# A change to a kernel

A Trainium2 kernel in raw Bass. Each change is traced through the code before it is run; then its result is given, and at the end why.

## The inputs

From the reference program:

~~~python
D_MODEL = 1024
BATCH = 1
SEQ = 256
DEPTH = 2
N_A_LAYERS = DEPTH // 2
N_B_LAYERS = DEPTH - N_A_LAYERS
D_FF = 2816
FFN_HALF = 0.5
EPS = 1e-6
MEM_TOKENS = 256
MEM_HEADS = 4
MEM_HEAD_DIM = 64
MEM_WIDTH = MEM_HEADS * MEM_HEAD_DIM
MIX_WIDTH = D_MODEL - MEM_WIDTH
CONV_CH = MIX_WIDTH
CONV_WIDTH = 3
MLA_HEADS = 6
QK_NOPE_DIM = 128
QK_ROPE_DIM = 64
QK_HEAD_DIM = QK_NOPE_DIM + QK_ROPE_DIM
V_HEAD_DIM = 128
Q_LORA_RANK = 384
KV_LORA_RANK = 256
ROPE_THETA = 10000.0
Q_BLOCK = 128
MEM_LEN = 256
D_RG = 1024
RG_BLOCKS = 4
RG_BLOCK = D_RG // RG_BLOCKS
RG_C = 8.0
CONV_W = 4
D_ML = 1024
ML_HEADS = 4
ML_HEAD_DIM = D_ML // ML_HEADS
ML_CHUNK = 128
D_XA = 1024
XA_HEADS = 4
XA_HEAD_DIM = D_XA // XA_HEADS
N_BRANCH = 3
N_IN = 2 * D_RG + 2 * D_ML + 2 * ML_HEADS + D_XA + N_BRANCH * D_MODEL
D_FF_2 = 3584
N_EXPERTS = 8
TOP_K = 2
MOE_BLOCK = 128
N_DENSE = (DEPTH + 1) // 2
N_MOE = DEPTH // 2
_drawn_inputs = setup_inputs
def setup_inputs(seed=0):
    out = dict(first_inputs(seed))
    for name, value in second_inputs(seed + 1).items():
        if name != "x":
            out[name + "_2"] = value
    return out
def setup_inputs(seed=0):
    import zlib
    import numpy as np
    out = dict(_drawn_inputs(seed))
    spreads = {}
    factors = {'mem_norm_g': 8.0,
     'g_mem_q': 8.0,
     'g_mem_k': 8.0,
     'g_q_lora': 8.0,
     'g_q_nope': 8.0,
     'g_q_rope': 8.0,
     'kv_norm_g': 6.234,
     'g_ckv': 7.4,
     'g_k_nope': 8.0,
     'g_k_rope': 8.0,
     'conv_rg_b_2': 182.032,
     'rg_b_a_2': 200.0,
     'rg_b_x_2': 200.0,
     'conv_ml_b_2': 11.475,
     'ml_b_i_2': 64.0,
     'ml_norm_g_2': 23.34,
     'mem_norm_g_2': 8.0,
     'b_merge_2': 3.699,
     'router_b_2': 39.36,
     'conv_rg_w_2': 22.352,
     'rg_w_a_2': 64.0,
     'rg_w_x_2': 64.0,
     'rg_lambda_2': 64.0,
     'norm_ffn_g_2': 8.0,
     'w_br_rg_2': 8.0}
    for name, (base, spread) in spreads.items():
        noise = np.random.default_rng([zlib.crc32(name.encode()), seed]).standard_normal(out[name].shape)
        drawn = base * np.exp(spread * noise) if base else spread * noise
        out[name] = jnp.asarray(drawn.astype(out[name].dtype))
    for name, factor in factors.items():
        out[name] = (out[name] * factor).astype(out[name].dtype)
    return out
~~~

## The kernel

This version passes the check below. Parts that the changes do not touch are left out, as marked.

~~~python
from contextlib import ExitStack
import numpy as np
import concourse.bass as bass
from concourse import mybir
F32 = mybir.dt.float32
F32R = mybir.dt.float32r
I32 = mybir.dt.int32
ACT = mybir.ActivationFunctionType
ALU = mybir.AluOpType
AXX = mybir.AxisListType.X
PARTS = 128
TOK = 256
TT = TOK // PARTS
D = 1024
KT = D // PARTS
# ... lines 16 to 23 left out
D_FF, D_FF2 = 2816, 3584
# ... lines 25 to 36 left out
def unit_plan():
    plan = []
    ffn = 3 * (D_FF // 256)
    plan += [("memkv0", 2), ("ffn00", ffn), ("conv_in", 10), ("out0", 4), ("ffn01", ffn)]
    plan += [("dkv", 1), ("kr", 1), ("uk", 1), ("uv", 1), ("memkv1", 2), ("ffn10", ffn),
             ("mla_in", 3), ("uq", 2), ("out1", 4), ("ffn11", ffn)]
    for l in range(2):
        plan += [(f"kv{l}", 8), (f"mu{l}", 4), (f"xq{l}", 4), (f"ax{l}", 4), (f"gx{l}", 4),
                 (f"wq{l}", 1), (f"wk{l}", 1), (f"wv{l}", 1), (f"ay{l}", 4), (f"mo{l}", 4),
                 (f"wa{l}", 1), (f"brx{l}", 4), (f"wx{l}", 1), (f"gr{l}", 4), (f"gm{l}", 4),
                 (f"brr{l}", 4), (f"brm{l}", 4), (f"wo{l}", 4)]
        if l == 0:
            plan += [("ffn2", 3 * (D_FF2 // 256))]
    total = sum(n for _, n in plan)
    plan += [("pad", -total % BODY)]
    start, at = {}, 0
    for name, n in plan:
        start[name] = at
        at += n
    return plan, start, at
PLAN, START, DENSE_UNITS = unit_plan()
# ... lines 58 to 64 stand in the diff
            ("brx", 0, 1), ("wx", 0, 1), ("brx", 1, 3), ("gr", 0, 4), ("gm", 0, 4), ("brm", 0, 4), ("brr", 0, 4),
            ("wo", 0, 4)]
    return [(f"{name}{l}", first, n) for name, first, n in runs]
def unit_order():
    out = []
    for name, n in PLAN:
        if name == "conv_in":
            out += [(name, 0, 1), ("memkv0", 0, 2), (name, 1, n - 1)]
        elif name == "mla_in":
            out += [("dkv", 0, 1), ("kr", 0, 1), (name, 0, 3), ("memkv1", 0, 2), ("uk", 0, 1), ("kv0", 0, 1), ("uv", 0, 1),
                    ("kv0", 1, 1), ("uq", 0, 1), ("kv0", 2, 1), ("uq", 1, 1), ("kv0", 3, 2)]
        elif name[:2] == "kv":
            out += layer_order(int(name[2]))
        elif name[:3] in ("ffn", "out"):
            out.append((name, 0, n))
    return out
RUNS = unit_order()
AT = {name: [] for name, n in PLAN}
STREAM, UNIT_OF = [], []
for name, first, n in RUNS:
    for j in range(first, first + n):
# ... lines 86 to 92 left out
def rotates(name):
    return name.rstrip("01") in ("memkv", "conv_in", "out", "dkv", "kr", "mla_in", "kv", "xq", "gx", "ax", "ay", "gr",
                                 "mu", "brx", "brr", "mo", "gm", "brm", "wo")
# ... lines 96 to 164 left out
    def add(self, name, n):
        self[name] = self.get(name, 0) + n
        return self[name]
    def now(self, name):
        return self.get(name, 0)
def two_blocks(nc, stream, experts, params, consts, positions, x_in, mem1, mem2, out):
    mem2_in = mem2
    ctx = ExitStack()
    with ctx:
        def sb(name, shape, dt=F32):
            return ctx.enter_context(nc.sbuf_tensor(name, shape, dt))
        def sem(name):
            return ctx.enter_context(nc.semaphore(name))
# ... lines 178 to 209 left out
        def page(i, tiles=KT, width=TOK):
            return page_of[i][:, 0:tiles * width].rearrange("p (k t) -> p k t", k=tiles)
        def padded(i, tiles, pad):
            return page_of[i][:, 0:tiles * (TOK + pad)].rearrange("p (k t) -> p k t", k=tiles)
# ... lines 214 to 256 left out
        normed = sem("normed")
# ... lines 258 to 296 left out
        lg_ready = sem("lg_ready")
        lge_ready = sem("lge_ready")
        sel_ready = sem("sel_ready")
        pos_done = sem("pos_done")
        cnt_ready = sem("cnt_ready")
        pick_ready = sem("pick_ready")
        gather_done = sem("gather_done")
        xs_ready = sem("xs_ready")
        gt_done = sem("gt_done")
        gt_ready = sem("gt_ready")
        ht_done = sem("ht_done")
        ht_hi_ready = sem("ht_hi_ready")
        ht_ready = sem("ht_ready")
        moe_hi = sem("moe_hi")
        moe_lo = sem("moe_lo")
        xs_hi_ready = sem("xs_hi_ready")
        ye_hi_ready = sem("ye_hi_ready")
        ye_ready = sem("ye_ready")
        sc_out = sem("sc_out")
        moe_x = sem("moe_x")
# ... lines 317 to 322 stand in the diff
        ml_split = sem("ml_split")
        final_ready = sem("final_ready")
        stored = sem("stored")
        block = ctx.enter_context(nc.Block())
        def wait(eng, s, value):
            if type(value) is int and value <= 0:
                return
            eng.wait_ge(s, value)
        class Steps:
            def __init__(self, eng, s):
                self.eng, self.s, self.n = eng, s, 0
            def did(self, ins):
                ins.then_inc(self.s, 1)
                self.n = self.n + 1
            def wait(self):
                wait(self.eng, self.s, self.n)
        def wait_read(eng, p):
            eng.wait_ge(bank_read[p % 3], p // 3 + 1)
        def ffn_banks(u0):
            last = (SLOT[u0] - 1) % 3
# ... lines 343 to 364 left out
            return a[64 * (h % 2):64 * (h % 2) + 64, h // 2, :]
        mem_raw, mem_n = page(3), (page(5), page(9))
        rs_x, rs_m, rs_xx = rs[:, 4 * TOK:5 * TOK], rs[:, 3 * TOK:4 * TOK], rs[:, 5 * TOK:6 * TOK]
        mem_k, mem_v, mem_q = page(10)[:, 4:6, :], page(10)[:, 6:8, :], page(11)[:, 6:8, :]
        gate_c, conv_u, conv_y = page(6, CT), padded(7, CT, 2), page(8, CT)
        k_nope, k_rot, k_rope = page(8)[:, 0:6, :], page(8)[:, 6:7, :], page(8)[:, 7:8, :]
        v_mla = tokens(11, MLA_HEADS * VHD)
        angle = page(10)
        sin_t, cos_t = angle[:, 1, :], angle[:, 2, :]
        c_kv, c_q, q_nope = page(7)[:, 0:2, :], page(7)[:, 2:5, :], page(9, MLA_HEADS)
        q_rope, q_rot = page(3)[:, 0:3, :], page(3)[:, 3:6, :]
        rs_flat, sg_flat = rs, sg[:, :, :].rearrange("p a b -> p (a b)")
        mem2 = page(4)
        def part(i):
            return expert_parts[:, lent_pages.index(i), 0:KT * TOK].rearrange("p (k t) -> p k t", k=KT)
        def tiles(hi, lo):
            return [[a[:, k, :] for k in range(KT)] for a in (hi, lo)]
        mem_parts = [hid_hi[:, i, j * TOK:(j + 1) * TOK] for i in range(2) for j in range(2)]
        conv_hi = [part(5)[:, k, :] for k in range(CT)] + mem_parts[0:2]
        conv_lo = [part(11)[:, k, :] for k in range(CT)] + mem_parts[2:4]
# ... lines 385 to 390 stand in the diff
        ml_parts, rg_parts, merged_parts = tiles(part(4), part(11)), tiles(part(5), part(9)), tiles(part(4), part(10))
        xk, xv, xq, gx = page(5), tokens(6, D), page(8), page(10)
        merged = gx
        ax, ay, gr = padded(9, KT, 3), page(7), page(3)
        mu, mo, gml = padded(7, KT, 3), page(3), page(8)
        rg_c, rg_r, rg_i, rg_a = page(6), page(9), page(5), page(1)
        ml_c, ml_q, ml_k, ml_v = page(3), page(11), page(4), tokens(5, D)
        ml_h = ml_y = ml_q
        rows = page(2)
        x2 = tokens(3, D)
        onehot = page(7, 4, SLOTS)
        scat, gate_slot = half_hi[:, 0, 0:TOK], small[:, 0:1]
        ye_hi, ye_lo = (a[:, :, :].rearrange("p a b -> p (a b)") for a in (hid_hi, hid_lo))
        scat_bank = (2, 4, 5, 6)
        xs_hi, xs_lo = (h_hi[:, 4 * i:4 * i + 4, :].rearrange("p k t -> p (k t)").rearrange("p (k s) -> p k s", k=KT)
                        for i in range(2))
        hT_hi, hT_lo = (h_lo[:, 4 * i:4 * i + 4, :].rearrange("p k t -> p (k t)").rearrange("p (i c) -> p i c", i=2)
                        for i in range(2))
        expert_ring = [ring[:, i, :] for i in range(RING)] + [page_of[i][:, 0:UNIT] for i in (6, 8, 2)]
        w_hi = [expert_parts[:, i, 0:UNIT] for i in range(RING)]
# ... lines 411 to 468 left out
        def _(pool):
            pool.dma_start(angle[:, 0, :].bitcast(I32), positions).then_inc(pos_loaded, 16)
            def low(u, r=0):
                for s in range(2):
                    h = 2 * RANK[u] + s
                    pool.wait_ge(hi_ready, 2 * BODY * r + (h + 1))
                    nc.gpsimd.tensor_tensor(half_lo[:, h % HALVES, :], ring[:, u % RING, s * HALF:(s + 1) * HALF],
                                            half_hi[:, h % HALVES, :].bitcast(F32), ALU.subtract).then_inc(lo_ready, 1)
# ... lines 477 to 491 left out
        def _(pe):
# ... lines 493 to 515 left out
            def parted(b, u, x_hi, x_lo, token_major, ready=None):
                for s in range(2):
# ... lines 518 to 520 left out
                    for m in range(2):
                        dst = b[:, m * 256:(m + 1) * 256]
                        for i in range(4):
                            k = 4 * s + i
                            start, stop = s == 0 and m == 0 and i == 0, s == 1 and i == 3
                            if token_major:
# ... lines 527 to 541 left out
            def opening(first, second=None):
                n = t.add("entry", 1)
                parts = [first + (0,), first + (1,)] + ([second + (0,)] if second else [])
                if n == 1:
                    for i, (b, u, m) in enumerate(parts):
# ... lines 547 to 553 left out
                for i, (b, u, m) in enumerate(parts):
# ... lines 555 to 563 left out
                for i, (b, u, m) in enumerate(parts):
# ... lines 565 to 592 left out
            def project(src, units, token_major=False, fresh=False, parts=None, ready=None):
                for u in units:
                    p = SLOT[u]
                    b = bank[p % 3]
                    wait(pe, bank_read[p % 3], p // 3)
                    if parts:
                        parted(b, u, parts[0], parts[1], token_major, ready if u == units[0] else None)
                        continue
                    if SPLIT[u]:
                        split_columns(b, u, 0, fresh and u == units[0])
                        continue
                    w = unit(u)
                    for m in range(2):
                        for k in range(KT):
                            cols = w[:, k * 256:(k + 1) * 256]
                            if token_major:
                                last = mm(b[:, m * 256:m * 256 + 256], src[:, k, m * PARTS:(m + 1) * PARTS], cols,
                                          start=k == 0, stop=k == KT - 1)
                            else:
                                last = mm(b[:, m * 256:m * 256 + 256], cols[:, m * PARTS:(m + 1) * PARTS], src[:, k, :],
                                          start=k == 0, stop=k == KT - 1)
                    last.then_inc(unit_done, 1)
# ... lines 615 to 639 left out
            def wait_normed():
                pe.wait_ge(normed, t.now("norm"))
            def ffn(u0, nf, beside=None):
                h0 = t.now("hid")
                pair = ffn_banks(u0)
                def gate_up(i, u, r=0):
                    for s in range(2):
                        split_columns(bank[pair[i % 2][s]], u + s, r)
                def down(i, u, r=0):
                    pe.wait_ge(hid_ready, 2 * r + (h0 + i + 1))
                    for k in range(2):
                        w_hi, w_lo = half(u, k, r)
                        for m in range(KT):
                            cols = slice(m * PARTS, (m + 1) * PARTS)
                            last = products(bank[4 + m // 2][:, (m % 2) * 256:(m % 2) * 256 + 256], w_hi[:, cols], w_lo[:, cols],
                                            hid_hi[:, i % 2, k * 256:(k + 1) * 256], hid_lo[:, i % 2, k * 256:(k + 1) * 256],
                                            i == 0 and k == 0 and m % 2 == 0, i == nf - 1 and k == 1 and m % 2 == 1, True)
                            if type(i) is int and i == nf - 1 and k == 1 and m in (1, 3, 5):
                                last.then_inc(pair_done, 1)
                        last.then_inc(first_done if k == 0 else unit_done, 1)
                for b in pair[0]:
                    wait_last_read(pe, u0, b)
                opening((bank[pair[0][0]], u0), (bank[pair[0][1]], u0 + 1))
                x_root = t.now("rs")
                if beside:
                    beside()
                wait(pe, rs_ready, x_root)
                wait_last_read(pe, u0, pair[1][0])
                gate_up(1, u0 + 2)
                wait(pe, rs_ready, t.now("rs"))
                down(0, u0 + 4)
                pairs = (nf - 3) // 2
                with pe.Fori(0, pairs) as r:
                    for s in range(2):
                        gate_up(2 + s, u0 + 5 + 3 * s, r)
                        down(1 + s, u0 + 7 + 3 * s, r)
                for i in range(2 + 2 * pairs, nf):
                    gate_up(i, u0 + 3 * i - 1)
                    down(i - 1, u0 + 3 * i + 1)
                down(nf - 1, u0 + 3 * nf - 1)
                t.add("hid", nf)
            def attention(heads, pieces, value, dv_tiles, dv, between=None, after=None, first=None):
# ... lines 682 to 700 left out
                def values(h):
                    pe.wait_ge(pt_ready, t.now("head"))
                    wait(pe, y_ready, t.now("y"))
                    for j in range(dv_tiles):
                        lo = 64 * (h % 2) if dv == 64 else 0
                        for m in range(TT):
                            last = mm(bank[7][lo:lo + dv, j * TOK:(j + 1) * TOK], value(h, j, m),
# ... lines 708 to 722 left out
            def rope(src, tiles):
                pe.wait_ge(rs_ready, t.now("rs"))
                for i in range(tiles):
                    wait(pe, rope_read, t.now("rope"))
                    mm(bank[3][:, 0:TOK], C("rot"), src[:, i, :], start=True, stop=True).then_inc(rope_done, 1)
                    t.add("rope", 1)
            def quad(src, u, kt, width, tiles):
                w = unit(u)
                wait(pe, quad_read, t.now("quad"))
                for m in range(tiles):
                    for k in range(kt):
                        last = mm(bank[4 + m // 2][:, (m % 2) * TOK:(m % 2 + 1) * TOK],
                                  w[:, k * width + m * PARTS:k * width + (m + 1) * PARTS], src[:, k, :],
                                  start=k == 0, stop=k == kt - 1)
                last.then_inc(unit_done, 1)
                t.add("quad", 1)
            def mem_attention(between=None, after=None, first=None):
                attention(MEM_HEADS, lambda h: [(MEM_HALF(mem_q, h), MEM_HALF(mem_k, h))],
                          lambda h, j, m: mem_v[:, m, h * MEM_HD:(h + 1) * MEM_HD], 1, MEM_HD, between, after, first)
            def x_norm():
                stream_norm()
                wait_normed()
# ... lines 745 to 754 stand in the diff
            mem_attention(lambda h: project(None, (conv[5:6], conv[7:8], conv[8:9], conv[9:10])[h]),
                          lambda h: project(None, conv[6:7] if h == 0 else []),
                          lambda: project(None, conv[4:5]))
            y_all = t.add("y", 1)
            def conv_in(s):
                for j in (0, 1):
                    wait_read(pe, SLOT[conv[7 + j]])
                if s == 1:
                    pe.wait_ge(y_ready, y_all)
            project(None, AT["out0"], parts=(conv_hi, conv_lo), ready=conv_in)
            ffn(AT["ffn01"][0], D_FF // 256)
            ffn(AT["ffn10"][0], D_FF // 256, lambda: norm(KT, KT, ones, bank[7]))
            t.add("norm", 1)
            wait_normed()
            project(H, AT["dkv"])
            w = unit(AT["kr"][0])
            p = SLOT[AT["kr"][0]]
            wait(pe, bank_read[p % 3], p // 3)
            for k in range(KT):
                last = mm(bank[p % 3][:, 0:TOK], w[:, k * PARTS:(k + 1) * PARTS], H[:, k, :], start=k == 0, stop=k == KT - 1)
            last.then_inc(unit_done, 1)
            mla, memkv, kv = AT["mla_in"], AT["memkv1"], AT["kv0"]
            project_opening(mla[0:2])
            norm(KVT, KVT, ones)
# ... lines 779 to 787 stand in the diff
            mem_k_normed = t.now("norm")
            pe.wait_ge(normed, c_kv_normed)
            quad(c_kv, AT["uk"][0], KVT, MLA_HEADS * NOPE, MLA_HEADS)
            pe.wait_ge(normed, c_kv_normed + 1)
            rope(k_rope, 1)
            project(mem2, kv[0:1])
            pe.wait_ge(rope_read, t.now("rope"))
            norm(MLA_HEADS, 1, ones)
            w = unit(AT["uv"][0])
            pe.wait_ge(quad_read, t.now("quad"))
            for m in range(TT):
                for s in range(2):
                    for k in range(KVT):
                        last = mm(bank[4 + 2 * m + s][:, 0:384], c_kv[:, k, m * PARTS:(m + 1) * PARTS],
                                  w[:, k * 768 + s * 384:k * 768 + (s + 1) * 384], start=k == 0, stop=k == KVT - 1)
            last.then_inc(unit_done, 1)
            t.add("quad", 1)
            project(mem2, kv[1:2])
            pe.wait_ge(normed, c_q_normed)
            quad(c_q, AT["uq"][0], QLT, 640, 5)
            project(mem2, kv[2:3])
# ... lines 809 to 857 left out
            pe.wait_ge(normed, mem_k_normed)
# ... lines 859 to 866 left out
            project(mem2, kv[4:5], token_major=True)
# ... lines 868 to 876 left out
            project(None, AT["out1"], parts=(mla_hi, mla_lo))
            ffn(AT["ffn11"][0], D_FF // 256)
            for l in range(2):
                U = {name[:-1]: AT[name] for name, n in PLAN if name[-1] == str(l) and name[:2] != "ff"}
                if l == 0:
                    project(mem2, U["kv"][5:6], token_major=True)
                    stream_norm()
                    project(mem2, U["kv"][6:8], token_major=True)
                else:
                    wait_normed()
                    mem2_parts = tiles(mem2_hi, mem2_lo)
                    project(None, U["kv"][0:2], parts=mem2_parts)
                    stream_norm()
                    project(None, U["kv"][2:4], parts=mem2_parts)
                    project(None, U["kv"][4:8], token_major=True, parts=mem2_parts)
# ... lines 892 to 966 left out
                project(None, U["brx"][0:1], parts=yx_parts)
# ... lines 968 to 970 left out
                project(None, U["brx"][1:2], parts=yx_parts)
                norm_round(2, 2)
                t.add("norm", 1)
                project(None, U["brx"][2:4], parts=yx_parts)
# ... lines 975 to 977 left out
                project(None, U["brm"], parts=ml_parts)
                pe.wait_ge(rg_split, l + 1)
                project(None, U["brr"], parts=rg_parts)
# ... lines 981 to 984 left out
                if l == 0:
                    project(None, U["wo"], parts=merged_parts, ready=merged_in)
                    ffn(AT["ffn2"][0], D_FF2 // 256, lambda: norm(KT, KT, ones, bank[7]))
# ... lines 988 to 1003 left out
            project(None, U["wo"][0:2], parts=merged_parts, ready=merged_in)
            for j in range(2):
                router(j)
                project(None, U["wo"][j + 2:j + 3], parts=merged_parts)
# ... lines 1008 to 1039 left out
            def scatter(n):
                pe.wait_ge(ye_ready, n + 1)
                for j in range(4):
                    for m in range(2):
                        cols = slice((2 * j + m) * PARTS, (2 * j + m + 1) * PARTS)
                        for i, part in enumerate((ye_hi, ye_lo)):
                            last = mm(bank[scat_bank[j]][:, m * TOK:(m + 1) * TOK], part[:, cols], scat, start=i == 0, stop=i == 1)
# ... lines 1047 to 1052 left out
            with pe.Fori(0, passes) as n:
# ... lines 1054 to 1056 left out
                def columns(u, b, c=0):
                    for k in range(KT):
                        if k % 2 == 0:
                            hi, lo = expert_half(u + k // 4, k // 2 % 2, c)
                        cols = slice((k % 4) * CHUNK, (k % 4 + 1) * CHUNK)
                        last = products(b[:, :], xs_hi[:, k, :], xs_lo[:, k, :], hi[:, cols], lo[:, cols], k == 0, k == KT - 1)
# ... lines 1063 to 1070 left out
                def down(i, u, c=0):
                    pe.wait_ge(ht_ready, NCHUNK * n + 2 * c + (i + 1))
                    for k in range(4):
                        hi, lo = expert_half(u + k // 2, k % 2, c)
                        rows_k = slice(k * SLOTS, (k + 1) * SLOTS)
                        for s in range(2):
                            cols = slice((k % 2) * D + s * 512, (k % 2) * D + (s + 1) * 512)
                            last = products(bank[5 + s][:, :], hT_hi[:, i % 2, rows_k], hT_lo[:, i % 2, rows_k],
                                            hi[:, cols], lo[:, cols], i == 0 and k == 0, i == NCHUNK - 1 and k == 3)
# ... lines 1080 to 1109 left out
        def _(act):
# ... lines 1111 to 1114 left out
            def roots(nk, gs, dim, dst=rs, at=0, guard=True):
                t.add("norm", 1)
                if guard:
                    wait(act, normed, t.now("norm") - 1)
# ... lines 1119 to 1133 left out
            def hi(u, s, h, r=0):
# ... lines 1135 to 1137 left out
            def feed(read, last):
                while t.now("half") < min(read + HALVES, 2 * len(SPLIT_UNITS)) and SPLIT_UNITS[t.now("half") // 2] <= last:
                    h = t.add("half", 1) - 1
                    hi(SPLIT_UNITS[h // 2], h % 2, h)
# ... lines 1142 to 1153 left out
            def step(u0, j, r, work=None):
                def ahead(g):
                    hi(u0 + g // 2, g % 2, 2 * RANK[u0] + g, r)
# ... lines 1157 to 1180 left out
            def opening_by_units(g, u0, units=None):
                for j in range(4):
                    if units:
                        done(units[j])
                    elif j == 3:
# ... lines 1186 to 1188 left out
            def ffn(u0, nf, beside=None, then=None):
                h0 = t.now("hid")
                def silu(i, r=0):
                    act.wait_ge(gate_scaled, 2 * r + (h0 + i + 1))
                    nc.scalar.activation(sg[:, i % 2, :], sg[:, i % 2, :], ACT.Silu).then_inc(sg_ready, 1)
                def chunk(i):
                    done(u0 + 3 * i - 1)
                    if i == nf - 1:
                        silu(i)
                    done(u0 + 3 * i)
                    if i < nf - 1:
                        silu(i)
                    done(u0 + 3 * i + 1)
                done(u0)
                first_half(u0 + 1)
                x_root()
                if beside:
                    beside()
                second_half(u0 + 1)
                silu(0)
                if then:
                    then()
                chunk(1)
                pairs = (nf - 3) // 2
                with act.Fori(0, pairs) as r:
                    for i in (2, 3):
                        step(u0, 3 * i - 1, r)
                        step(u0, 3 * i, r, lambda: silu(i, r))
                        step(u0, 3 * i + 1, r)
                t.add("half", 12 * pairs)
                for i in range(2 + 2 * pairs, nf):
                    chunk(i)
                done(u0 + 3 * nf - 1)
                t.add("hid", nf)
# ... lines 1223 to 1243 left out
            def ffn_x(u0, nf, beside=None, then=None):
                ffn(u0, nf, beside, then)
# ... lines 1246 to 1260 left out
            opening(gain("norm_g", 0), AT["ffn00"][0])
            act.wait_ge(loaded, 32)
            ffn_x(AT["ffn00"][0], D_FF // 256, mem_squares, mem_root)
            conv, memkv = AT["conv_in"], AT["memkv0"]
# ... lines 1265 to 1269 left out
            done(memkv[0])
            wait_read(act, SLOT[memkv[0]])
            norm(mem_k, 2, 1, MEM_HD)
            done(memkv[1])
# ... lines 1274 to 1284 left out
            opening_by_units(gain("norm_g", 2), AT["ffn01"][0], AT["out0"])
            ffn_x(AT["ffn01"][0], D_FF // 256)
# ... lines 1287 to 1291 left out
            ffn_x(AT["ffn10"][0], D_FF // 256, mem2_squares, mem_root)
            mla, memkv = AT["mla_in"], AT["memkv1"]
# ... lines 1294 to 1307 left out
            done(memkv[0])
# ... lines 1309 to 1311 left out
            done(memkv[1])
            roots(QLT, QLT, Q_LORA, sg_flat, 0, guard=False)
            wait_read(act, SLOT[memkv[0]])
# ... lines 1315 to 1380 left out
            opening_by_units(gain("norm_g", 5), AT["ffn11"][0], AT["out1"])
            ffn_x(AT["ffn11"][0], D_FF // 256)
            for l in range(2):
# ... lines 1384 to 1401 left out
                act.wait_ge(normed, t.now("norm"))
# ... lines 1403 to 1477 left out
                wait(act, normed, t.add("norm", 1) - 1)
# ... lines 1479 to 1484 left out
                for j in range(4):
                    read_out(U["gr"], j, gr, ACT.Sigmoid, lambda i: P("b_merge", (l * 3) * KT + i))
                    if j < 2:
                        ks = slice(4 * j, 4 * j + 4)
                        act.wait_ge(normed, t.now("norm"))
                        nc.scalar.activation(part(4)[:, ks, :], ml_y[:, ks, :], ACT.Copy).then_inc(ml_high, 1)
# ... lines 1491 to 1493 left out
                nc.scalar.activation(part(5), rg_r[:, :, :], ACT.Copy).then_inc(rg_high, 1)
# ... lines 1495 to 1499 left out
                if l == 0:
                    opening_by_units(gain("norm_ffn_g", 0), AT["ffn2"][0], U["wo"])
                    act.dma_start(mem2, mem2_in).then_inc(mem_loaded, 16)
                    ffn_x(AT["ffn2"][0], D_FF2 // 256, lambda: mem2_squares(1), mem_root)
            for j in range(4):
                done(U["wo"][j])
# ... lines 1506 to 1585 left out
        def _(dve):
# ... lines 1587 to 1589 left out
            def did(ins):
                steps.did(ins)
                steps.wait()
            def tick(s, n=1, at=0):
                v.memset(mark[:, at:at + 1], 0.0).then_inc(s, n)
            def norm(src, nk, gs, g, dst, signal=normed, split=False, r=rs, at=0):
# ... lines 1596 to 1606 left out
                if split:
                    n = t.add("split", 1)
                    for i in range(2):
                        dve.wait_ge(h_hi_ready, 2 * n - 1 + i)
                        v.tensor_tensor(h_lo[:, 4 * i:4 * i + 4, :], H[:, 4 * i:4 * i + 4, :],
                                               h_hi[:, 4 * i:4 * i + 4, :].bitcast(F32), ALU.subtract).then_inc(h_split, 1)
# ... lines 1613 to 1616 left out
            def x_low(g, j):
                dve.wait_ge(xg_hi, 4 * t.now("entry") + j + 1)
                for k in (2 * j, 2 * j + 1):
                    last = v.scalar_tensor_tensor(h_lo[:, k, :], X[:, k, :], g(k), h_hi[:, k, :].bitcast(F32),
                                                  ALU.mult, ALU.subtract)
# ... lines 1622 to 1629 left out
            def ffn(u0, nf, scale, beside=()):
                h0 = t.now("hid")
                pair = ffn_banks(u0)
                def hidden(i, odd):
                    dve.wait_ge(unit_done, ffn_unit(u0, i) + 1)
                    v.tensor_tensor(sg[:, odd, :].rearrange("p (m t) -> p m t", m=2), two(bank[pair[odd][0]]), both(rs_x),
                                    ALU.mult).then_inc(gate_scaled, 1)
                    dve.wait_ge(unit_done, ffn_unit(u0, i) + 2)
                    v.tensor_tensor(hid[:, odd, :].rearrange("p (m t) -> p m t", m=2), two(bank[pair[odd][1]]), both(rs_x),
                                    ALU.mult).then_inc(hid_step, 1)
                    dve.wait_ge(hid_step, 3 * i + (3 * h0 + 1))
                    dve.wait_ge(sg_ready, i + (h0 + 1))
                    v.tensor_tensor(hid[:, odd, :], sg[:, odd, :], hid[:, odd, :], ALU.mult).then_inc(hid_step, 1)
                    dve.wait_ge(hid_step, 3 * i + (3 * h0 + 2))
                    v.tensor_copy(hid_hi[:, odd, :], hid[:, odd, :]).then_inc(hid_step, 1)
                    dve.wait_ge(hid_step, 3 * i + (3 * h0 + 3))
                    v.tensor_tensor(hid_lo[:, odd, :], hid[:, odd, :], hid_hi[:, odd, :].bitcast(F32), ALU.subtract)\
                     .then_inc(hid_ready, 1)
                    if type(i) is int and i < len(beside):
                        beside[i]()
                x_scale()
                by_pairs(dve, nf, max(2, len(beside) + len(beside) % 2), hidden)
                t.add("hid", nf)
                for j in range(4):
                    if j < 3:
                        dve.wait_ge(pair_done, t.add("pair", 1))
                    else:
                        dve.wait_ge(unit_done, u0 + 3 * nf)
                    v.scalar_tensor_tensor(X[:, 2 * j:2 * j + 2, :], two(bank[4 + j]), scale,
                                           X[:, 2 * j:2 * j + 2, :], ALU.mult, ALU.add).then_inc(x_ready, 1)
                t.add("x", 1)
# ... lines 1661 to 1697 left out
            def add_x(u, g=None, beside=None):
                for j in range(4):
# ... lines 1700 to 1705 left out
                    tick(x_ready, at=j)
# ... lines 1707 to 1713 left out
            def convolve(src, tiles, taps, w, b, dst):
                did(v.memset(src[:, :, 0:taps - 1], 0.0))
                for tap in range(taps):
                    for i in range(tiles):
# ... lines 1718 to 1720 left out
                        elif tap == 0:
# ... lines 1722 to 1742 left out
            def angles(i, shift):
                ang, turn = angle[:, 3, :], angle[:, 4, :]
                if i == 1:
                    dve.wait_ge(pos_loaded, 16)
                    did(v.tensor_copy(ang, angle[:, 0, :].bitcast(I32)))
                    did(v.tensor_scalar(ang, ang, C("inv_freq"), None, ALU.mult))
                MAGIC = 1.5 * 2.0 ** 23
                C1 = 6.28125
                C2 = float(np.float32(np.round((TWO_PI - C1) * 2.0 ** 20) / 2.0 ** 20))
                C3 = TWO_PI - C1 - C2
                red = angle[:, i, :]
                did(v.tensor_scalar(turn, ang, 1.0 / TWO_PI, shift, ALU.mult, ALU.add))
                did(v.tensor_scalar(turn, turn, MAGIC, None, ALU.add))
                did(v.tensor_scalar(turn, turn, -MAGIC, None, ALU.add))
                did(v.scalar_tensor_tensor(red, turn, -C1, ang, ALU.mult, ALU.add))
                did(v.scalar_tensor_tensor(red, turn, -C2, red, ALU.mult, ALU.add))
                did(v.scalar_tensor_tensor(red, turn, -C3, red, ALU.mult, ALU.add))
                if shift:
                    did(v.tensor_scalar(red, red, np.pi / 2, None, ALU.add))
                ins = v.tensor_scalar(red, red, 3.1415925, -3.1415925, ALU.min, ALU.max)
                if i == 1:
                    did(ins)
                else:
                    ins.then_inc(sin_in, 1)
            def rope(src, tiles, dst):
                dve.wait_ge(sin_ready, 1)
                for i in range(tiles):
                    dve.wait_ge(rope_done, t.add("rope", 1))
                    did(v.tensor_tensor(at_s[:, 0:TOK], bank[3][:, 0:TOK], sin_t, ALU.mult))
                    did(v.tensor_tensor(dst[:, i, :], src[:, i, :], cos_t, ALU.mult))
                    v.tensor_tensor(dst[:, i, :], dst[:, i, :], at_s[:, 0:TOK], ALU.add).then_inc(rope_read, 1)
                    dve.wait_ge(rope_read, t.now("rope"))
            def mem_scale():
                dve.wait_ge(mem_in, 16)
                dve.wait_ge(rs_ready, t.add("rs", 1))
                did(v.reciprocal(rs_m, rs_m))
            def mem_part(l, ks):
# ... lines 1780 to 1789 stand in the diff
                return v.tensor_tensor(lo, got, hi.bitcast(F32), ALU.subtract)
# ... lines 1791 to 1796 stand in the diff
                did(v.memset(gate_w[:, :, :], 0.0))
                both_gates = P("w_if", 0, 2 * KT * 2 * HEADS).rearrange("p (k c) -> p k c", k=2 * KT)
                v.tensor_copy(gate_w[:, :, 0:HEADS], both_gates[:, :, 0:HEADS])
                v.tensor_copy(gate_w[:, :, 32:32 + HEADS], both_gates[:, :, HEADS:2 * HEADS]).then_inc(gate_w_ready, 1)
            def lam_start():
                gates_apart()
                lam = P("lam", 0, 2 * KT)
                v.scalar_tensor_tensor(lamt[:, 0, :], lam, -1.0, lam, ALU.mult, ALU.max).then_inc(abs_ready, 1)
            def lam_middle():
                dve.wait_ge(exp_ready, 1)
                log1p_start(lamt[:, 0, :], lamt[:, 1, :], lamt[:, 2, :], lamt[:, 3, :])
            def lam_end():
                lam = P("lam", 0, 2 * KT)
                log1p_end(lamt[:, 1, :], lamt[:, 2, :], lamt[:, 3, :])
                did(v.tensor_scalar(lamt[:, 4, :], lam, -1.0, 0.0, ALU.mult, ALU.max))
                did(v.scalar_tensor_tensor(lamt[:, 4, :], lamt[:, 1, :], 2.0, lamt[:, 4, :], ALU.mult, ALU.add))
                did(v.tensor_scalar(lamt[:, 5, :], lamt[:, 4, :], -8.0, None, ALU.mult))
                did(v.tensor_scalar(lamt[:, 6, :], lamt[:, 4, :], 4.0, None, ALU.mult))
            def mem_first():
                mem_scale()
# ... lines 1817 to 1823 stand in the diff
            x_scale()
            did(v.tensor_tensor(rs_xx, rs_x, rs_x, ALU.mult))
            read_out(conv, 0, mem_q, rs_x)
            read_out(memkv, 0, mem_k)
            norm(mem_q, 2, 1, lambda k: P("g_mem_q", 0), mem_q)
            read_out(memkv[1:], 0, mem_v)
            norm(mem_k, 2, 1, lambda k: P("g_mem_k", 0), mem_k)
            for j in range(3):
                read_out(conv[1:], j, gate_c, rs_xx)
            v.memset(conv_u[:, :, 0:2], 0.0)
            def conv_in(j):
                p = SLOT[conv[4 + j]]
                dve.wait_ge(unit_done, conv[4 + j] + 1)
                v.tensor_tensor(conv_u[:, 2 * j:2 * j + 2, 2:], two(bank[p % 3]), gate_c[:, 2 * j:2 * j + 2, :],
                                ALU.mult).then_inc(bank_read[p % 3], 1)
            def convolution(j):
                wait_read(dve, SLOT[conv[4 + j]])
                for tap in range(3):
                    for i in (2 * j, 2 * j + 1):
                        x_, w = conv_u[:, i, tap:tap + TOK], P("conv_w", tap * CT + i)
                        if tap == 0:
# ... lines 1845 to 1850 left out
            def gate_b(j):
                q = SLOT[conv[7 + j]]
                dve.wait_ge(unit_done, conv[7 + j] + 1)
                pair, got = slice(2 * j, 2 * j + 2), two(bank[q % 3])
                did(v.tensor_tensor(got, got, conv_y[:, pair, :], ALU.mult))
                did(v.tensor_copy(part(5)[:, pair, :], got))
                v.tensor_tensor(part(11)[:, pair, :], got, part(5)[:, pair, :].bitcast(F32), ALU.subtract)\
                 .then_inc(bank_read[q % 3], 1)
            def beside_head(h):
                if h == 0:
                    conv_in(1)
                    convolution(0)
                if h == 1:
                    conv_in(2)
                    convolution(1)
                if h == 2:
                    convolution(2)
                    gate_b(0)
                if h == 3:
                    gate_b(1)
            mem_attention(lambda: conv_in(0), beside_head)
# ... lines 1872 to 1878 stand in the diff
                if KT - 1 in ks:
                    last.then_inc(normed, 1)
                    t.add("norm", 1)
            def mem2_part(ks, l=0):
                if 0 in ks:
                    dve.wait_ge(mem_loaded, 16 * (l + 1))
                    dve.wait_ge(rs_ready, t.add("rs", 1))
                    did(v.reciprocal(rs_m, rs_m))
                for k in ks:
                    last = v.scalar_tensor_tensor(mem2[:, k, :], mem2[:, k, :], P("mem_norm_g2", l * KT + k), rs_m, ALU.mult, ALU.mult)
                if l == 1:
                    did(last)
                elif KT - 1 in ks:
                    last.then_inc(normed, 1)
                    t.add("norm", 1)
            def mem2_high():
                did(v.tensor_copy(mem2_hi, mem2))
            def mem2_low():
                v.tensor_tensor(mem2_lo, mem2, mem2_hi.bitcast(F32), ALU.subtract).then_inc(normed, 1)
                t.add("norm", 1)
            x_lows(gain("norm_g", 3))
            ffn(AT["ffn10"][0], D_FF // 256, 0.5, (lambda: kv_part(range(0, 4)), lambda: kv_part(range(4, 8)),
# ... lines 1901 to 1916 left out
            read_out(AT["memkv1"], 0, mem_k)
            norm(c_q, QLT, QLT, lambda k: P("g_q_lora", k), c_q, r=sg_flat)
            read_out(AT["memkv1"][1:], 0, mem_v)
# ... lines 1920 to 1987 left out
            add_x(AT["out1"], gain("norm_g", 5))
            ffn(AT["ffn11"][0], D_FF // 256, 0.5)
            t.add("quad", 4)
            for l in range(2):
# ... lines 1992 to 2017 left out
                def gate_rows(h):
# ... lines 2019 to 2026 left out
                    if h == 3:
                        did(v.tensor_tensor(row(0), row(3), row(5), ALU.subtract))
# ... lines 2029 to 2035 left out
                def put(h):
                    hi = yx_hi[h // 2][:, 2 * (h % 2):2 * (h % 2) + 2, :]
                    did(v.tensor_copy(hi, two(bank[7])))
                    return v.tensor_tensor(part(8)[:, 2 * h:2 * h + 2, :], two(bank[7]), hi.bitcast(F32), ALU.subtract)
# ... lines 2040 to 2070 left out
                def gated(name, gate, split=False):
                    for j in range(4):
# ... lines 2073 to 2076 left out
                        if split:
                            did(v.tensor_tensor(got, got, merged[:, pair, :], ALU.add))
                            did(v.tensor_copy(part(4)[:, pair, :], got))
                            v.tensor_tensor(part(10)[:, pair, :], got, part(4)[:, pair, :].bitcast(F32), ALU.subtract)\
# ... lines 2081 to 2087 left out
                def ml_norm(ks):
                    for k in ks:
# ... lines 2090 to 2099 left out
                ml_norm(range(4, 8)).then_inc(normed, 1)
# ... lines 2101 to 2107 left out
                v.tensor_tensor(part(11), ml_y[:, :, :], part(4).bitcast(F32), ALU.subtract).then_inc(ml_split, 1)
# ... lines 2109 to 2113 left out
                v.tensor_tensor(part(9), rg_r[:, :, :], part(5).bitcast(F32), ALU.subtract).then_inc(rg_split, 1)
# ... lines 2115 to 2128 left out
                if l == 0:
                    add_x(U["wo"], gain("norm_ffn_g", 0))
                    ffn(AT["ffn2"][0], D_FF2 // 256, 1.0, (lambda: mem2_part(range(0, 4), 1), lambda: mem2_part(range(4, 8), 1),
                                                          mem2_high, mem2_low))
                else:
                    add_x(U["wo"], None, router_in)
# ... lines 2135 to 2159 left out
            def low(u, c=0, n=0):
                for s in range(2):
                    dve.wait_ge(moe_hi, 2 * EXPERT_UNITS * n + 24 * c + (2 * u + s + 1))
                    v.tensor_tensor(w_lo[u % RING][:, s * HALF:(s + 1) * HALF], expert_ring[u % BODY][:, s * HALF:(s + 1) * HALF],
                                    w_hi[u % RING][:, s * HALF:(s + 1) * HALF].bitcast(F32), ALU.subtract).then_inc(moe_lo, 1)
# ... lines 2165 to 2192 left out
            tick(moe_x, 4)
# ... lines 2194 to 2199 left out
            def gathered(n, ahead):
                for half in range(2):
                    dve.wait_ge(gather_done, 2 * n + (2 * ahead + half + 1))
                    got, part = bank[2 + half][:, :].rearrange("p (k s) -> p k s", k=4), slice(4 * half, 4 * half + 4)
                    v.tensor_copy(xs_hi[:, part, :], got).then_inc(xs_hi_ready, 1)
                    dve.wait_ge(xs_hi_ready, 2 * n + (2 * ahead + half + 1))
                    v.tensor_tensor(xs_lo[:, part, :], got, xs_hi[:, part, :].bitcast(F32), ALU.subtract).then_inc(xs_ready, 1)
            def taken(n):
                for s in range(2):
                    dve.wait_ge(ye_hi_ready, 2 * n + (s + 1))
                    cols = slice(s * 512, (s + 1) * 512)
                    last = v.scalar_tensor_tensor(ye_lo[:, cols], bank[5 + s][:, :], gate_slot, ye_hi[:, cols].bitcast(F32),
                                                  ALU.mult, ALU.subtract)
# ... lines 2213 to 2228 left out
            def expert(n, more):
# ... lines 2230 to 2240 left out
                def turned(i, c=0):
                    dve.wait_ge(ht_hi_ready, NCHUNK * n + 2 * c + (i + 1))
                    v.tensor_tensor(hT_lo[:, i % 2, :], bank[4][:, :], hT_hi[:, i % 2, :].bitcast(F32), ALU.subtract)\
# ... lines 2244 to 2318 left out
def kernel(**inputs):
# ... lines 2320 to 2323 left out
    w["memkv0"], w["memkv1"] = (_columns(x) for x in a["w_mem_kv"])
    for l in range(2):
        for i in range(2):
            w13 = a["ffn_w13"][l, i]
            w[f"ffn{l}{i}"] = _ffn(w13[:, :D_FF], w13[:, D_FF:], a["ffn_w2"][l, i])
# ... lines 2329 to 2342 left out
    for l in range(2):
# ... lines 2344 to 2348 left out
        for name, x in (("ax", z[:, :D]), ("ay", z[:, D:2 * D]), ("mu", z[:, 2 * D:3 * D]), ("mo", z[:, 3 * D:4 * D]),
                        ("gr", gates[:, :D]), ("gm", gates[:, D:2 * D]), ("gx", gates[:, 2 * D:]),
                        ("brx", a["w_br_xa_2"][l]), ("brr", a["w_br_rg_2"][l]), ("brm", a["w_br_ml_2"][l]),
                        ("wo", a["w_out_2"][l])):
            w[f"{name}{l}"] = (_halves if is_split(f"{name}{l}") else _columns)(x)
# ... lines 2354 to 2394 left out
~~~

## The check

Each version is built for the chip and then run in the instruction-level simulator with its race detector on. The run must end, and the outputs must be finite and agree with the reference within bounds. A version can fail by a data race, a semaphore race, a deadlock, NaN or inf, wrong values, a read of memory that it has not written, or a refusal by the build. The simulator fills memory that was never written with NaN and refuses most reads of bytes that still belong to an earlier tile.

## Change 1, to the kernel above

~~~diff
--- before.py
+++ after.py
@@ -58,7 +58,7 @@
 def is_split(name):
     return name[:3] == "ffn" or name in ("conv_in", "mla_in") or name[:2] in ("xq", "gx", "ax", "ay", "gr", "mu", "mo", "gm")
 def is_parted(name):
-    return is_split(name) or name == "kv1" or name[:2] in ("br", "wo") or name in ("out0", "out1")
+    return is_split(name) or name == "kv1" or name[:2] in ("br", "wo") or name in ("out0", "out1", "memkv0", "memkv1")
 def layer_order(l):
     runs = [("kv", 0, 8) if l else ("kv", 5, 3), ("mu", 0, 4), ("xq", 0, 4), ("ax", 0, 4), ("gx", 0, 4), ("wv", 0, 1), ("ay", 0, 1),
             ("wq", 0, 1), ("ay", 1, 1), ("wk", 0, 1), ("ay", 2, 1), ("wa", 0, 1), ("ay", 3, 1), ("mo", 0, 4),
@@ -317,6 +317,7 @@
         moe_sg = sem("moe_sg")
         moe_hid = sem("moe_hid")
         rg_made = sem("rg_made")
+        mem_split = sem("mem_split")
         rg_high = sem("rg_high")
         rg_split = sem("rg_split")
         ml_high = sem("ml_high")
@@ -385,6 +386,7 @@
         mla_hi = [part(10)[:, k, :] for k in range(6)] + mem_parts[0:2]
         mla_lo = [hid_lo[:, i, j * TOK:(j + 1) * TOK] for i in range(2) for j in range(2)] \
             + [part(10)[:, k, :] for k in (6, 7)] + mem_parts[2:4]
+        mem_split_in = ((part(9), part(5)), (part(5), part(9)))
         mem2_hi, mem2_lo = part(9), part(10)
         yx_hi = [a[:, :, :].rearrange("p i (j t) -> p (i j) t", j=2) for a in (hid_hi, hid_lo)]
         yx_parts = ([yx_hi[k // 4][:, k % 4, :] for k in range(KT)], tiles(part(8), part(8))[0])
@@ -745,10 +747,10 @@
             ffn(AT["ffn00"][0], D_FF // 256, lambda: norm(KT, KT, ones, bank[7]))
             conv, memkv = AT["conv_in"], AT["memkv0"]
             project_opening(conv[0:1])
-            wait_normed()
-            project(mem_n[0], memkv[0:1])
+            pe.wait_ge(mem_split, 1)
+            project(None, memkv[0:1], parts=tiles(*mem_split_in[0]))
             norm(2, 1, C("blocks"))
-            project(mem_n[0], memkv[1:2], token_major=True)
+            project(None, memkv[1:2], token_major=True, parts=tiles(*mem_split_in[0]))
             norm(2, 1, C("blocks"))
             project(None, conv[1:4])
             wait_normed()
@@ -779,9 +781,10 @@
             c_kv_normed = t.now("norm")
             project(None, mla[2:3])
             norm(1, 1, C("blocks"))
-            project(mem_n[1], memkv[0:1])
+            pe.wait_ge(mem_split, 2)
+            project(None, memkv[0:1], parts=tiles(*mem_split_in[1]))
             norm(2, 1, C("blocks"))
-            project(mem_n[1], memkv[1:2], token_major=True)
+            project(None, memkv[1:2], token_major=True, parts=tiles(*mem_split_in[1]))
             norm(QLT, QLT, ones)
             c_q_normed = t.now("norm")
             norm(2, 1, C("blocks"))
@@ -1780,10 +1783,9 @@
                 for k in ks:
                     last = v.scalar_tensor_tensor(mem_n[l][:, k, :], mem_raw[:, k, :], P("mem_norm_g", l * KT + k), rs_m,
                                                   ALU.mult, ALU.mult)
-                if l == 1:
-                    did(last)
-                elif KT - 1 in ks:
-                    last.then_inc(normed, 1)
+                did(last)
+                if l == 0 and KT - 1 in ks:
+                    tick(normed)
                     t.add("norm", 1)
             def put_parts(got, hi, lo):
                 did(v.tensor_copy(hi, got))
@@ -1791,6 +1793,11 @@
             def mem_put(h):
                 r = slice(64 * (h % 2), 64 * (h % 2) + 64)
                 return put_parts(bank[7][r, 0:TOK], mem_parts[h // 2][r, :], mem_parts[2 + h // 2][r, :])
+            def mem_high(l):
+                did(v.tensor_copy(mem_split_in[l][0], mem_n[l]))
+            def mem_low(l):
+                hi, lo = mem_split_in[l]
+                v.tensor_tensor(lo, mem_n[l], hi.bitcast(F32), ALU.subtract).then_inc(mem_split, 1)
             def mem_attention(early=None, between=None):
                 attention(MEM_HEADS, MEM_HD ** -0.5, None, mem_put, early, between)
             def gates_apart():
@@ -1817,7 +1824,7 @@
                 mem_part(0, range(0, 4))
             x_lows(gain("norm_g", 0))
             dve.wait_ge(loaded, 32)
-            ffn(AT["ffn00"][0], D_FF // 256, 0.5, (mem_first, lambda: mem_part(0, range(4, 8)), lambda: angles(1, 0.0),
+            ffn(AT["ffn00"][0], D_FF // 256, 0.5, (mem_first, lambda: mem_part(0, range(4, 8)), lambda: mem_high(0), lambda: mem_low(0), lambda: angles(1, 0.0),
                                                      lambda: angles(2, 0.25), lam_start))
             conv, memkv = AT["conv_in"], AT["memkv0"]
             x_lows(gain("norm_g", 1))
@@ -1872,7 +1879,8 @@
             gate_b(2)
             tick(y_ready)
             add_x(AT["out0"], gain("norm_g", 2))
-            ffn(AT["ffn01"][0], D_FF // 256, 0.5, (lam_middle, lam_end, lambda: mem_part(1, range(0, 4)), lambda: mem_part(1, range(4, 8))))
+            ffn(AT["ffn01"][0], D_FF // 256, 0.5, (lam_middle, lam_end, lambda: mem_part(1, range(0, 4)), lambda: mem_part(1, range(4, 8)),
+                                                     lambda: mem_high(1), lambda: mem_low(1)))
             def kv_part(ks):
                 for k in ks:
                     last = v.scalar_tensor_tensor(H[:, k, :], X[:, k, :], P("kv_norm_g", k), rs_x, ALU.mult, ALU.mult)
~~~

### Trace

1. The hunks, in order.
- `is_parted` gains `memkv0` and `memkv1`, so `SPLIT`, `SPLIT_UNITS` and `RANK` gain two units (four halves) per layer.
- New semaphore `mem_split`.
- `mem_split_in = ((part(9), part(5)), (part(5), part(9)))`.
- PE, first layer: `wait_normed()` becomes a wait for `mem_split` 1. Both `memkv0` projections take `parts=`.
- PE, second layer: a wait for `mem_split` 2, and both `memkv1` projections take `parts=`.
- `mem_part` ends with `did(last)` always, and `l == 0` signals by `tick(normed)`.
- New `mem_high(l)` and `mem_low(l)` on DVE.
- `ffn00` has 7 `beside` entries instead of 5. `ffn01` has 6 instead of 4.

2. Is `part(i)` separate memory from `page(i)`? The definition of `page_of` is left out. The passing code has `v.tensor_tensor(part(11), ml_y[:, :, :], part(4)...)` with `ml_y = page(11)`, then `part(9)` from `rg_r = page(9)`, and `merged = page(10)` split with `part(10)`. `part` cuts `0:KT * TOK` out of a wider row, as a padded page would need. All this suggests that `part(i)` is the same memory as `page(i)`. The stricter reading, aliasing, is used below.

3. With aliasing, `mem_n[0] = page(5)`. `mem_high(0)` copies it into `part(9)`. `mem_low(0)` computes page 5 minus `part(9)` into `part(5)`, in place. For l=1, `mem_n[1] = page(9)`, the high part goes to `part(5)` and the low part in place to `part(9)`. The swapped order matches. The opposite order would have destroyed the source, and this one does not. Input and output of the in-place op have the same address and step, so no partial overlap arises, and `tensor_tensor` has no 2-port mode.

4. Is read-after-write on DVE covered? The Trainium skill's Vector engine page says that the pipeline DRAIN does not make a same-engine read-after-write safe, and that a semaphore does. `mem_part(0, range(0, 4))` ends with `did(last)`, and so does `range(4, 8)`. Only the last of four instructions increments, but the queue is strict FIFO and it finishes behind the other three. `mem_high` is itself a `did`, so its copy has landed before `mem_low` reads it. Both new ops start all operands at partition 0, which excludes the two-quadrant hang.

5. `normed` counts. Old: one increment when `KT - 1 in ks`, at l=0. New: `if l == 0 and KT - 1 in ks: tick(normed)` plus `t.add("norm", 1)`. The count stays 1. `tick` writes `mark[:, 0:1]`, and `add_x` spreads four close ticks over `at=j`, so does this one collide? The next printed tick is `tick(y_ready)`, after dozens of `did` waits. No earlier tick is printed.

6. Removed `wait_normed()` on PE. It ordered the PE behind `mem_part(0)`, hence behind the root that read bank 7. `mem_split` 1 is incremented by `mem_low(0)`, later on the same FIFO than the tick, so everything the old wait implied still holds. `mem_low(1)` brings it to 2. One engine increments in order, and the waits are for 1 and 2, so neither can be met by a wrong increment.

7. Page 9 in layer 0, from `ffn00` chunk 2 until `memkv0[1]`. Printed users include `mem_n[1]` (in `ffn01`), `q_nope` (MLA), `ax` and `rg_r` (later). None overlaps. Conv uses pages 6, 7, 8; `mem_k`, `mem_v` and the angles use page 10; `mem_q` uses 11. Scratch pages of left-out ACT helpers cannot be seen.

8. Page 5 in layer 0. `gate_b` writes `part(5)[:, pair, :]` while the PE may still read `part(5)` as the low part? On DVE, `read_out(memkv[1:], 0, mem_v)` comes before `gate_b`, and its value is the finished unit. That closes the reuse. `mem_part(1, ...)` writing page 9 over the old high part is even later.

9. Page 5 in layer 1. `mem_high(1)` writes `part(5)` as `ffn01` entry 4. The last reader is `out0` through `conv_hi`. DVE runs `add_x(AT["out0"], ...)` first, and that consumes all `out0` units. From there to `memkv1`, page 5 must survive `ffn10` and the start of MLA. `kv_part` writes `H`; `mem2` is page 4; `c_kv`, `c_q` are page 7; `k_rope` page 8; `q_rope` page 3. `xk = page(5)` is filled from `kv0` units, and PE projects `kv[0:1]` after both `memkv1` units. `q_nope = page(9)` comes from `uq`, also later. ACT's `mem2_squares` destination is left out.

10. Peeling on DVE. `by_pairs(dve, nf, max(2, len + len % 2), hidden)`: `ffn00` goes from 6 to 8 of 11 chunks, leaving 3; `ffn01` from 4 to 6, leaving 5. Every `beside[i]` with i up to 6 falls on an integer chunk, so `Steps.n` is not advanced inside a loop. Parity remains even, so `odd` buffers match. The body of `by_pairs` is left out, but both leftovers are odd, as 5 and 7 were.

11. Moved work: `angles(1)` goes to chunk 4, `angles(2)` to 5, `lam_start` to 6. `angles` writes page 10 slices 1 to 4. `mem_k` in slices 4:6 is written after `ffn00`. No printed ACT line inside `ffn00` waits for `sin_in` or `abs_ready`, so the delay gives no cycle.

12. Weight path. Does `parted` suit these weights? `w["memkv0"], w["memkv1"] = (_columns(x) ...)`, the layout that `project` read with `k * 256`. `parted` uses `k = 4 * s + i`, and `kv1` already takes both orders, including `token_major=True`. The host code is unchanged, so the host layout stays `_columns`. Shapes: `tiles(hi, lo)` yields 8 slices of 128 x 256 each, as `parts[0]` and `parts[1]`.

13. Can the half supply deadlock? ACT already has `done(memkv[0])` and `done(memkv[1])` in both layers, and `feed(read, last)` runs over `SPLIT_UNITS`, up to `read + HALVES`. Layer 0: PE runs conv[0], memkv[0], norm, memkv[1], norm, conv[1:4]. ACT's `norm(mem_k...)` sits between the two `done`s, and its PE sums follow memkv[1]. Halves of memkv[1] must be fed by then. `done(memkv[0])` feeds at least the next unit if `HALVES` is 2 or more. Layer 1: `done(memkv[1])` precedes `roots(QLT...)`, and PE has memkv[1] before `norm(QLT...)`. The order agrees. Inside the ffn loops the offset `2 * RANK[u0] + g` is computed, so a shift of four halves only moves the start slot. The bodies of `done` and the Pool order are left out.

14. Space: no new SBUF tensor, one more semaphore. The total semaphore count cannot be formed. DVE operands are all SBUF, and the PE high and low operands use the same `part` form that `conv_hi` and `kv1` already use.

15. Weighing. No fault follows from the printed lines. The riskiest new access is `mem_high(1)` and `mem_low(1)` holding pages 5 and 9 across `ffn10`. Their write side is closed by `add_x(AT["out0"], ...)`, and their read side by `pe.wait_ge(mem_split, 2)`. The remaining doubt is unseen scratch use of page 9 or 5 and the feed order on ACT. The forecast is a pass.

Verdict before the run: it passes the check (chance of passing: 77 in 100).

### Result

The version passed the check.

## Why change 1 passed

A near version deadlocked:

~~~text
DeadlockException: Deadlock detected!
simulate(): machine quiescent with 64 timeline(s) still parked — deadlock:
  core 0 I-14660: parked on SemWait { wait: SyncWait { sync_type: semaphore, id: 139, ant_name: Some("normed"), wait_mode: sem_ge_imm, wait_value: Some(1), wait_reg: None }, receive_overhead_ns: 4 }
  core 0 I-17471: parked on SemWait { wait: SyncWait { sync_type: semaphore, id: 138, ant_name: Some("rs_ready"), wait_mode: sem_ge_imm, wait_value: Some(4), wait_reg: None }, receive_overhead_ns: 7 }
[cut]
~~~

From that version to this one:

~~~diff
--- before.py
+++ after.py
@@ -1785,4 +1785,7 @@
                                                   ALU.mult, ALU.mult)
                 did(last)
+                if l == 0 and KT - 1 in ks:
+                    tick(normed)
+                    t.add("norm", 1)
             def put_parts(got, hi, lo):
                 did(v.tensor_copy(hi, got))
~~~

The place that could most easily have broken is the signal at the end of `mem_part(0, range(4, 8))`. The change makes `did(last)` unconditional, and that call increments the DVE's own step semaphore instead of `normed`. The count is restored by `if l == 0 and KT - 1 in ks:` with `tick(normed)` and `t.add("norm", 1)`.

`normed` is cumulative. On the ACT side `roots` runs `t.add("norm", 1)` and then, unless it is called with `guard=False`, `wait(act, normed, t.now("norm") - 1)`, so every guarded norm expects the one before it to have been signalled. Replacing the PE's `wait_normed()` by `pe.wait_ge(mem_split, 1)` removes one PE wait but not this ACT wait.

The near version lacks exactly those three lines. Its message shows I-14660 parked on `normed` at 1, the first value, and I-17471 parked on `rs_ready` at 4. The message names no engines. Likely the first is the ACT guard of the norm after the memory root, and the second a consumer of the root that ACT then never produced. The deciding rule comes from the code: while the waits on `normed` keep their counts, moving the increment off `normed` requires putting it back once.

On a chip. No chip run of this version is shown, and a pass in the simulator leaves that open.

The trace in hindsight. Step 5 decided it: "The count stays 1" is the fact whose absence stopped the near version. It did not name the ACT guard in `roots` that depends on the count, and step 6 followed only the PE wait. The recounts hold: `by_pairs` peels 8 and 6 of 11 chunks, leaving 3 and 5, and `lam_start` is entry 6. Step 2 rests on inference, since `page_of` and `lent_pages` are left out. Steps 7, 9, 12 and 13 rest partly on left-out lines. In the simulator, the pass settles the doubts about scratch use of pages 5 and 9 and about the feed order on ACT.

To carry over. When a change moves a producer's increment from a shared cumulative semaphore to another one, check that the old semaphore still receives the same number of increments, and list the waits on every engine, not only the wait being replaced.
